# Narrow-expert activation: the PE step that folds the two partition halves and turns them to feature-major

A Trainium2 kernel in Tile, reviewed for correctness before it was run.

## The reference

~~~python
import math
import jax
import jax.numpy as jnp
from jax import lax
import numpy as np
D_MODEL = 1024
BATCH = 1
SEQ = 256
DEPTH = 2
N_MIXERS = 2
CONV_WIDTH = 3
N_HEADS = 8
HEAD_DIM = 64
V_DIM = 2 * HEAD_DIM
ROPE_THETA = 500000.0
ROT_DIM = HEAD_DIM // 4
Q_BLOCK = 128
D_FF = 2816
N_EXPERTS = 8
TOP_K = 2
D_FF_EXPERT = 3584
RMS_EPS = 1e-6
N_CONV_LAYERS = (DEPTH + 1) // 2
N_ATTN_LAYERS = DEPTH // 2
kernel_name = 'hybrid_shortconv_diffattn_moe_encoder'
def rmsnorm(x, g):
    xf = x.astype(jnp.float32)
    y = xf * lax.rsqrt(jnp.mean(xf * xf, axis=-1, keepdims=True) + RMS_EPS)
    return (y * g.astype(jnp.float32)).astype(x.dtype)
def swiglu(h, w1, w3, w2):
    return (jax.nn.silu(h @ w1) * (h @ w3)) @ w2
def short_conv_mixer(h, w_in, conv_w, w_out):
    S = h.shape[1]
    b_gate, c_gate, v = jnp.split(h @ w_in, 3, axis=-1)
    u = c_gate * v
    pad = CONV_WIDTH // 2
    up = jnp.pad(u, ((0, 0), (pad, pad), (0, 0)))
    conv = sum(up[:, j:j + S] * conv_w[j] for j in range(CONV_WIDTH))
    return (b_gate * conv) @ w_out
def rope_partial(t, cos, sin):
    half = ROT_DIM // 2
    t1 = t[..., :half]
    t2 = t[..., half:ROT_DIM]
    return jnp.concatenate([t1 * cos - t2 * sin, t2 * cos + t1 * sin, t[..., ROT_DIM:]], axis=-1)
def diff_attention(h, positions, w_in, q_norm, k_norm, lam_q1, lam_k1, lam_q2, lam_k2, subln, w_out, lambda_init):
    Bsz, S, _ = h.shape
    q, k, v = jnp.split(h @ w_in, 3, axis=-1)
    q = rmsnorm(q.reshape(Bsz, S, N_HEADS, 2, HEAD_DIM), q_norm)
    k = rmsnorm(k.reshape(Bsz, S, N_HEADS, 2, HEAD_DIM), k_norm)
    v = v.reshape(Bsz, S, N_HEADS, V_DIM)
    inv_freq = ROPE_THETA ** (-jnp.arange(0, ROT_DIM, 2, dtype=jnp.float32) / ROT_DIM)
    ang = positions.astype(jnp.float32)[..., None] * inv_freq
    cos = jnp.cos(ang)[:, :, None, None, :].astype(h.dtype)
    sin = jnp.sin(ang)[:, :, None, None, :].astype(h.dtype)
    q = rope_partial(q, cos, sin) * (HEAD_DIM ** -0.5)
    k = rope_partial(k, cos, sin)
    lam = (jnp.exp(jnp.sum(lam_q1.astype(jnp.float32) * lam_k1.astype(jnp.float32)))
           - jnp.exp(jnp.sum(lam_q2.astype(jnp.float32) * lam_k2.astype(jnp.float32)))
           + lambda_init)
    n_blk = S // Q_BLOCK
    qb = q.reshape(Bsz, n_blk, Q_BLOCK, N_HEADS, 2, HEAD_DIM).transpose(1, 0, 2, 3, 4, 5)
    def block(q_blk):
        s = jnp.einsum('bqhcd,bkhcd->bhcqk', q_blk, k).astype(jnp.float32)
        p = jax.nn.softmax(s, axis=-1)
        a = p[:, :, 0] - lam * p[:, :, 1]
        return jnp.einsum('bhqk,bkhe->bqhe', a.astype(v.dtype), v)
    o = lax.map(block, qb)
    o = o.transpose(1, 0, 2, 3, 4).reshape(Bsz, S, N_HEADS, V_DIM)
    o = rmsnorm(o, subln) * (1.0 - lambda_init)
    return o.reshape(Bsz, S, N_HEADS * V_DIM) @ w_out
def moe_swiglu(h, router, w1, w3, w2):
    Bsz, S, D = h.shape
    t = h.reshape(Bsz * S, D)
    logits = (t @ router).astype(jnp.float32)
    top_v, top_i = lax.top_k(logits, TOP_K)
    gates = jax.nn.softmax(top_v, axis=-1)
    combine = jnp.sum(jax.nn.one_hot(top_i, N_EXPERTS, dtype=jnp.float32) * gates[..., None], axis=1)
    out = jnp.zeros_like(t)
    for e in range(N_EXPERTS):
        out = out + combine[:, e:e + 1].astype(t.dtype) * swiglu(t, w1[e], w3[e], w2[e])
    return out.reshape(Bsz, S, D)
def setup_inputs(seed: int = 0) -> dict:
    key = jax.random.key(seed)
    ks = iter(jax.random.split(key, 32))
    D = D_MODEL
    QKV = 2 * N_HEADS * HEAD_DIM * 2 + N_HEADS * V_DIM
    def nrm(shape, scale):
        return jax.random.normal(next(ks), shape, jnp.float32) * scale
    def gain(shape):
        return 1.0 + 0.05 * jax.random.normal(next(ks), shape, jnp.float32)
    return {
        'x': jax.random.normal(next(ks), (BATCH, SEQ, D), jnp.float32),
        'positions': jnp.broadcast_to(jnp.arange(SEQ, dtype=jnp.int32), (BATCH, SEQ)),
        'norm_mix': gain((DEPTH, D)),
        'norm_ffn': gain((DEPTH, D)),
        'conv_in': nrm((N_CONV_LAYERS, D, 3 * D), D ** -0.5),
        'conv_w': nrm((N_CONV_LAYERS, CONV_WIDTH, D), CONV_WIDTH ** -0.5),
        'conv_out': nrm((N_CONV_LAYERS, D, D), D ** -0.5),
        'attn_in': nrm((N_ATTN_LAYERS, D, QKV), D ** -0.5),
        'q_norm': gain((N_ATTN_LAYERS, HEAD_DIM)),
        'k_norm': gain((N_ATTN_LAYERS, HEAD_DIM)),
        'lam_q1': nrm((N_ATTN_LAYERS, HEAD_DIM), 0.1),
        'lam_k1': nrm((N_ATTN_LAYERS, HEAD_DIM), 0.1),
        'lam_q2': nrm((N_ATTN_LAYERS, HEAD_DIM), 0.1),
        'lam_k2': nrm((N_ATTN_LAYERS, HEAD_DIM), 0.1),
        'subln': gain((N_ATTN_LAYERS, V_DIM)),
        'attn_out': nrm((N_ATTN_LAYERS, N_HEADS * V_DIM, D), (N_HEADS * V_DIM) ** -0.5),
        'ffn_w1': nrm((N_CONV_LAYERS, D, D_FF), D ** -0.5),
        'ffn_w3': nrm((N_CONV_LAYERS, D, D_FF), D ** -0.5),
        'ffn_w2': nrm((N_CONV_LAYERS, D_FF, D), D_FF ** -0.5),
        'router': nrm((N_ATTN_LAYERS, D, N_EXPERTS), D ** -0.5),
        'moe_w1': nrm((N_ATTN_LAYERS, N_EXPERTS, D, D_FF_EXPERT), D ** -0.5),
        'moe_w3': nrm((N_ATTN_LAYERS, N_EXPERTS, D, D_FF_EXPERT), D ** -0.5),
        'moe_w2': nrm((N_ATTN_LAYERS, N_EXPERTS, D_FF_EXPERT, D), D_FF_EXPERT ** -0.5),
    }
def reference(x, positions, norm_mix, norm_ffn, conv_in, conv_w, conv_out, attn_in, q_norm, k_norm,
              lam_q1, lam_k1, lam_q2, lam_k2, subln, attn_out, ffn_w1, ffn_w3, ffn_w2,
              router, moe_w1, moe_w3, moe_w2):
    for i in range(DEPTH):
        j = i // N_MIXERS
        h = rmsnorm(x, norm_mix[i])
        if i % N_MIXERS == 0:
            x = x + short_conv_mixer(h, conv_in[j], conv_w[j], conv_out[j])
        else:
            lambda_init = 0.8 - 0.6 * math.exp(-0.3 * i)
            x = x + diff_attention(h, positions, attn_in[j], q_norm[j], k_norm[j], lam_q1[j], lam_k1[j],
                                   lam_q2[j], lam_k2[j], subln[j], attn_out[j], lambda_init)
        h = rmsnorm(x, norm_ffn[i])
        f = i // 2
        if i % 2 == 0:
            x = x + swiglu(h, ffn_w1[f], ffn_w3[f], ffn_w2[f])
        else:
            x = x + moe_swiglu(h, router[f], moe_w1[f], moe_w3[f], moe_w2[f])
    return x
_drawn_inputs = setup_inputs
def setup_inputs(seed=0):
    import zlib
    import numpy as np
    out = dict(_drawn_inputs(seed))
    spreads = {}
    factors = {'lam_q1': 3.224, 'lam_k1': 8.0, 'lam_q2': 2.744, 'lam_k2': 5.128}
    for name, (base, spread) in spreads.items():
        noise = np.random.default_rng([zlib.crc32(name.encode()), seed]).standard_normal(out[name].shape)
        drawn = base * np.exp(spread * noise) if base else spread * noise
        out[name] = jnp.asarray(drawn.astype(out[name].dtype))
    for name, factor in factors.items():
        out[name] = (out[name] * factor).astype(out[name].dtype)
    return out
~~~

## The kernel before

This version passed the check below.

Parts that the change does not touch are left out, as marked.

~~~python
import math
from contextlib import ExitStack
import numpy as np
import concourse.bass as bass
import concourse.tile as tile
from concourse import mybir
from concourse.bass import ds
from concourse._compat import with_exitstack
F32 = mybir.dt.float32
F32R = mybir.dt.float32r
I32 = mybir.dt.int32
BF16 = mybir.dt.bfloat16
AF = mybir.ActivationFunctionType
OP = mybir.AluOpType
AX = mybir.AxisListType
ET = mybir.EngineType
PSUM = bass.MemoryType.PSUM
P = 128
D = 1024
KD = D // P
NT = 256
NB = NT // P
DFF = 2816
KF = DFF // P
NE = 8
DFE = 3584
KE = DFE // P
NH = 8
HD = 64
ROT = 16
THETA = 500000.0
EPS = 1e-6
LAMBDA_INIT = 0.8 - 0.6 * math.exp(-0.3 * 1)
UNIT = 2048
RAW = 7
SPL = 4
HIS = SPL + 1
GT = 15
GB = 3
HB = 1
NARROW = 64
ORDER = (0, 7, 1, 6, 2, 5, 3, 4)
WIDE = 4
# ... lines 44 to 58 left out
def kernel_body(ctx: ExitStack, tc: tile.TileContext, x_in, positions, norm_mix, norm_ffn, conv_in,
# ... lines 60 to 62 left out
    V, S, T = nc.vector, nc.scalar, nc.tensor
    const = ctx.enter_context(tc.tile_pool(name="const", bufs=1))
    small = ctx.enter_context(tc.tile_pool(name="small", bufs=2))
    rawp = ctx.enter_context(tc.tile_pool(name="raw", bufs=RAW))
    splp = ctx.enter_context(tc.tile_pool(name="spl", bufs=SPL))
    work = ctx.enter_context(tc.tile_pool(name="work", bufs=2))
    psum = ctx.enter_context(tc.tile_pool(name="psum", bufs=4, space=PSUM))
    def mm_bank(name="mm"):
        return psum.tile([P, 512], F32, name=name, tag="mm", bufs=4)
    def yd_bank(name="yd"):
        return psum.tile([P, 512], F32, name=name, tag="yd", bufs=2)
    def tp_bank(name="tp"):
        return psum.tile([P, 512], F32, name=name, tag="tp", bufs=2)
# ... lines 76 to 82 left out
    class Stream:
# ... lines 84 to 93 left out
        def dma_to(self, j):
            while self.nd <= min(j, len(self.units) - 1):
                src, nk, nf = self.units[self.nd]
                src = src()
                r = rawp.tile([P, UNIT], F32, name="raw", tag="raw")
# ... lines 99 to 105 left out
        def high_to(self, j):
            while self.nh <= min(j, len(self.units) - 1):
# ... lines 108 to 110 left out
                hi = splp.tile([P, UNIT], F32R, name="whi", tag="whi", bufs=HIS)
# ... lines 112 to 120 left out
        def split_to(self, j):
            while self.ns <= min(j, len(self.units) - 1):
# ... lines 123 to 126 left out
                lo = splp.tile([P, UNIT], F32R, name="wlo", tag="wlo", bufs=SPL)
# ... lines 128 to 155 left out
    FCH = [(c0, min(512, DFF - c0)) for c0 in range(0, DFF, 512)]
    FPARTS = [(0, 3), (3, len(FCH))]
# ... lines 158 to 168 left out
    ECH = DFE // 512
    LAG = 2
# ... lines 171 to 198 left out
    x = const.tile([P, NB, D], F32)
# ... lines 200 to 202 left out
    def load_gain(key, ap, row, eng=nc.gpsimd):
        g = work.tile([P, D], F32, name="gain", tag="gain", bufs=1)
# ... lines 205 to 207 left out
    hp = phases.enter_context(tc.tile_pool(name="hp", bufs=1))
    ph1 = ctx.enter_context(ExitStack())
    p1 = ph1.enter_context(tc.tile_pool(name="p1", bufs=1))
    p1s = ph1.enter_context(tc.tile_pool(name="p1s", bufs=1))
    jp = p1.tile([P, P], I32)
    nc.gpsimd.iota(jp, pattern=[[1, P]], base=0, channel_multiplier=-1)
    ident = const.tile([P, P], F32)
    V.tensor_scalar(ident, jp, 0.0, None, op0=OP.is_equal)
    nc.sync.dma_start(x[:, 0, :], xf[0])
    nc.sync.dma_start(x[:, 1, :], xf[1])
    load_gain("conv", norm_mix, 0, nc.sync)
    st.dma_to(4)
    rows = p1.tile([24, P], F32)
    nc.sync.dma_start(rows, conv_w.rearrange("o l (k p) -> (o l k) p", p=P))
    posi = p1s.tile([P, NB], I32)
    nc.sync.dma_start(posi, positions.rearrange("o (b p) -> p (o b)", p=P))
    rows2 = p1.tile([3 + KD, P], F32)
# ... lines 225 to 229 left out
    grot = p1s.tile([P, 2, ROT], F32)
    lams = p1.tile([P, 4, HD], F32)
# ... lines 232 to 235 left out
    rsb = p1s.tile([P, KD, NE], F32)
    nc.sync.dma_start(rsb, router[0].rearrange("(k p) e -> p k e", p=P))
    st.dma_to(RAW - 1)
    warm = const.tile([P, 1], F32)
    V.memset(warm, 0.0)
    S.activation(warm, warm, AF.Silu)
    slot1 = const.tile([P, P], F32)
    nc.gpsimd.iota(slot1, pattern=[[1, P]], base=1, channel_multiplier=0, allow_small_or_imprecise_dtypes=True)
    jme = p1s.tile([P, NE, NE], F32)
    nc.gpsimd.iota(jme, pattern=[[-1, NE], [1, NE]], base=0, channel_multiplier=0,
                   allow_small_or_imprecise_dtypes=True)
    lower = const.tile([P, NE, NE], F32)
    tri = const.tile([P, P], BF16)
    ones = const.tile([P, P], BF16)
    def rsqrt(m, n, out=None):
        def t_(name, dt=F32):
            return small.tile([P, n], dt, name=name, tag=f"{name}{n}")
# ... lines 253 to 277 left out
    def norm_begin():
        return work.tile([P, D], F32, name="y", tag="y"), small.tile([P, 2], F32, name="ss", tag="ss")
    def rstd_of(ss, out=None):
        m = small.tile([P, 1], F32, name="ms", tag="ms")
# ... lines 282 to 292 left out
    def transpose4(src, c0=0):
        tp = tp_bank()
        for c in range(4):
            T.transpose(tp[:, c * P:(c + 1) * P], src[:, (c0 + c) * P:(c0 + c + 1) * P], ident)
        return tp.rearrange("p (c t) -> p c t", c=4)
    def norm_T(b, hh, hl):
# ... lines 299 to 354 left out
    def hpair():
        return (hp.tile([P, KD, NT], F32R, name="hh", tag="hh"), hp.tile([P, KD, NT], F32R, name="hl", tag="hl"))
    later = prepare_attention(dict(nc=nc, V=V, S=S, T=T, const=const, p1s=p1s, posi=posi, grot=grot, lams=lams, rows2=rows2,
                                   ident=ident, tp_bank=tp_bank, rsb=rsb, jme=jme, lower=lower, jp=jp, tri=tri,
                                   ones=ones), got := {})
    def spare(n):
        for _ in range(n):
            next(later, None)
    with ph1:
# ... lines 364 to 370 left out
        tpc = tp_bank()
        T.transpose(tpc[:, 0:24], rows, ident[:24, :24])
        cw_col = const.tile([P, 24], F32)
        V.tensor_copy(cw_col, tpc[:, 0:24])
        def gtile():
            return (p1.tile([P, 4, NT], F32R, name="gh", tag="gh", bufs=GB),
                    p1.tile([P, 4, NT], F32R, name="gl", tag="gl", bufs=GB))
# ... lines 378 to 392 left out
        for j in range(4):
            pc = cproj(3 * j)
            csb = work.tile([P, 512], F32, name="csb", tag="w0")
# ... lines 396 to 398 left out
            u = work.tile([P, 2, NT], F32, name="u", tag="w1")
            V.tensor_tensor(u.rearrange("p m t -> p (m t)"), pv, csb, op=OP.mult)
            cv = work.tile([P, 2, NT], F32, name="cv", tag="w1")
# ... lines 402 to 408 left out
            z = work.tile([P, 2, NT], F32, name="z", tag="w0")
# ... lines 410 to 432 left out
        for part, (n0, n1) in enumerate(FPARTS):
# ... lines 434 to 438 left out
            def ffn_unit(b, i):
# ... lines 440 to 449 left out
                if which == 1:
                    s1b[b] = work.tile([P, 512], F32, name="s1", tag="w0")
                    S.activation(s1b[b][:, :cw], o, AF.Silu)
                    return
                g = work.tile([P, 512], F32, name="g", tag="w1")
# ... lines 455 to 457 left out
                for c in range(m):
                    T.transpose(tp[:, c * P:(c + 1) * P], g[:, c * P:(c + 1) * P], ident)
                if n not in gt:
                    gt[n] = gtile()
# ... lines 462 to 482 left out
    with ExitStack() as ph:
        p2 = ph.enter_context(tc.tile_pool(name="p2", bufs=1))
        qT = p2.tile([P, NH, NT], F32, name="qT")
        kT = p2.tile([P, NH, NT], F32, name="kT", tag="kT")
# ... lines 487 to 489 left out
        def qk_unit(b, i):
# ... lines 491 to 499 left out
            if name == "v":
                if j == 0:
                    vt[b] = work.tile([P, D], F32, name="vt", tag="y")
                S.activation(vt[b][:, j * 512:(j + 1) * 512], bank, AF.Copy)
                return
            if (name, b) == ("q", 0):
                ssd[j] = small.tile([P, 32], F32, name="ss32", tag="ss32")
            t = p2.tile([P, 8, HD], F32, name="qkn", tag="t2k", bufs=6)
            S.activation(t.rearrange("p a d -> p (a d)"), bank, AF.Copy)
            sq = work.tile([P, 8, HD], F32, name="sq", tag="w0")
# ... lines 510 to 513 left out
        def qk_norm(j):
            m = small.tile([P, 32], F32, name="m32", tag="m32")
            V.tensor_scalar(m, ssd[j], EPS, None, op0=OP.add)
            rstd = rsqrt(m, 32)
            H = ROT // 2
            for b in range(NB):
                for nm, o, (c, s) in (("q", 16 * b, rope_q), ("k", 16 * b + 8, rope_k)):
                    t = qkn[b, nm, j]
                    V.tensor_tensor(t, t, rstd[:, o:o + 8].unsqueeze(2).to_broadcast([P, 8, HD]), op=OP.mult)
                    rr = work.tile([P, 2, 8, ROT], F32, name="rot", tag="w0")
# ... lines 524 to 538 left out
        def scores(i):
            b, h = steps[i]
            nmx = small.tile([P, 2], F32, name="nmx", tag="nmx")
            p = p2.tile([P, 2, NT], F32, name="p", tag="t2k", bufs=6)
            sm = small.tile([P, 2], F32, name="sm", tag="sm", bufs=4)
            sc = [mm_bank("sc")[:, :NT], yd_bank("sc")[:, :NT]]
            for c in range(2):
                r = slice(c * HD, (c + 1) * HD)
                T.matmul(sc[c], lhsT=qT[r, h, tok(b)], rhs=kT[r, h, :], start=True, stop=True)
            for c in range(2):
                V.tensor_reduce(nmx[:, c:c + 1], sc[c], axis=AX.X, op=OP.max, negate=True)
                S.activation(p[:, c, :], sc[c], AF.Exp, bias=nmx[:, c:c + 1], accum_out=sm[:, c:c + 1])
            pr[i] = (p, sm)
        def weigh(i):
            p, sm = pr.pop(i)
            r = small.tile([P, 2], F32, name="r", tag="r", bufs=4)
            V.reciprocal(r, sm)
            w = small.tile([P, 1], F32, name="w", tag="w")
# ... lines 557 to 560 left out
        def weights_T(i):
            a, r = an.pop(i)
            tp = tp_bank()
            for kb in range(NB):
                T.transpose(tp[:, kb * P:(kb + 1) * P], a[:, kb * P:(kb + 1) * P], ident)
            aT = work.tile([P, NT], F32, name="aT", tag="w0")
            S.activation(aT, tp[:, :NT], AF.Copy)
            av[i] = (aT, r, tp)
        def attend(i):
# ... lines 570 to 576 left out
            if h % 4 == 0:
                osb[b, c] = work.tile([P, 4, P], F32, name="osb", tag="w1")
                oss[b, c] = small.tile([P, 4], F32, name="os", tag="os")
# ... lines 580 to 582 left out
            if h % 4 == 3:
                m = small.tile([P, 4], F32, name="m4", tag="m4")
# ... lines 585 to 641 left out
        rstdm = const.tile([P, NB], F32, name="rstdm")
        rstds = [rstdm[:, b:b + 1] for b in range(NB)]
        xt = p2.tile([P, NH, NT], F32, name="xt", tag="kT").rearrange("p h k -> p (h k)")
        logit = const.tile([P, NB, NE], F32, name="logit")
        sel1 = const.tile([P, NB, NE], F32, name="sel1")
        sel = const.tile([P, NB, NE], BF16, name="sel")
# ... lines 648 to 662 left out
        def rank_block(b):
# ... lines 664 to 666 left out
            gt = small.tile([P, NE, NE], F32, name="gt", tag="gt", bufs=2)
            eq = small.tile([P, NE, NE], F32, name="eq", tag="eq", bufs=2)
# ... lines 669 to 672 left out
            rank = small.tile([P, NE], F32, name="rank", tag="rank", bufs=2)
# ... lines 674 to 678 left out
        def routing(half):
            route_half(1, half)
            if half == 0:
                rank_block(0)
                rstd_of(nrm[0][1], rstds[0])
        down.last(1, 3, routing, True)
        rstd_of(nrm[1][1], rstds[1])
        rank_block(1)
        u0 += 4
    phases.close()
    p3 = ctx.enter_context(tc.tile_pool(name="p3", bufs=1))
    p3s = ctx.enter_context(tc.tile_pool(name="p3s", bufs=1))
    slotn = p3.tile([P, P], F32)
    nc.gpsimd.iota(slotn, pattern=[[0, 2], [1, NARROW]], base=1, channel_multiplier=0,
                   allow_small_or_imprecise_dtypes=True)
    eids = p3s.tile([P, NE], F32)
    nc.gpsimd.iota(eids, pattern=[[1, NE]], base=0, channel_multiplier=0, allow_small_or_imprecise_dtypes=True)
    hm = [nrm[b][0] for b in range(NB)]
    def bc(t):
        return t.unsqueeze(2).to_broadcast([P, NB, NE])
    def small2(name):
        return p3s.tile([P, NB], F32, name=name)
    def small8(name):
        return p3s.tile([P, NB, NE], F32, name=name)
    pp = tp_bank("pos")
    T.matmul(pp[:, 0:NE], lhsT=tri, rhs=sel[:, 0, :], start=True, stop=True)
    T.matmul(pp[:, NE:2 * NE], lhsT=ones, rhs=sel[:, 0, :], start=True, stop=False)
    T.matmul(pp[:, NE:2 * NE], lhsT=tri, rhs=sel[:, 1, :], start=False, stop=True)
    posm = small8("posm")
    V.scalar_tensor_tensor(posm, pp[:, :2 * NE].rearrange("p (b e) -> p b e", b=NB), 1.0, sel, op0=OP.add,
                           op1=OP.mult)
    def one_hot(e, slots, scale=None, table=None):
        table = posm if table is None else table
        pe = p3.tile([P, NB, P], F32, name="pe", tag="pe", bufs=2)
        for b in range(NB):
            if scale:
                late["V"] = V.tensor_scalar(pe[:, b, :], slots, table[:, b, e:e + 1], scale[b], op0=OP.is_equal,
                                            op1=OP.mult)
            else:
                V.tensor_scalar(pe[:, b, :], slots, table[:, b, e:e + 1], None, op0=OP.is_equal)
        return pe
    pending = []
    def in_units(n, fn):
        pending.append([n, fn])
    def unit_done():
        for p in pending[:]:
            p[0] -= 1
            if p[0] <= 0:
                pending.remove(p)
                p[1]()
    prep = []
    def some(gen):
        prep.append(gen)
        def go():
            for _ in range(5):
                while prep and next(prep[0], prep) is prep:
                    prep.pop(0)
            if prep:
                in_units(1, go)
        if len(prep) == 1:
            in_units(1, go)
    def flush():
        while pending:
            unit_done()
    def gather(pe, later=lambda n, fn: fn()):
        xh = p3.tile([P, KD, P], F32R, name="xh", tag="xh", bufs=2)
        xl = p3.tile([P, KD, P], F32R, name="xl", tag="xl")
        def part(q):
            tp = tp_bank()
            for c in range(4):
                k = 4 * q + c
                for b in range(NB):
                    T.matmul(tp[:, c * P:(c + 1) * P], lhsT=hm[b][:, k * P:(k + 1) * P], rhs=pe[:, b, :],
                             start=b == 0, stop=b == NB - 1)
            later(1, lambda: split(xh[:, 4 * q:4 * q + 4, :], xl[:, 4 * q:4 * q + 4, :],
                                   tp.rearrange("p (c t) -> p c t", c=4)))
        part(0)
        later(1, lambda: part(1))
        return xh, xl
    def gather_narrow(pe):
        xp = p3.tile([P, KD, P], F32R, name="xp", tag="xh", bufs=2)
        tp = tp_bank()
        for k in range(KD):
            for b in range(NB):
                T.matmul(tp[:, k * NARROW:(k + 1) * NARROW], lhsT=hm[b][:, k * P:(k + 1) * P], rhs=pe[:, b, :NARROW],
                         start=b == 0, stop=b == NB - 1)
        in_units(1, lambda: split(xp[:, :, :NARROW], xp[:, :, NARROW:], tp.rearrange("p (k t) -> p k t", k=KD)))
        return (xp,)
    comb = small8("comb")
    def gates():
        m1, m2 = small2("m1"), small2("m2")
        V.tensor_reduce(m1, logit, axis=AX.X, op=OP.max)
        yield
        rest = small8("rest")
        V.scalar_tensor_tensor(rest, sel1, -3.0e38, logit, op0=OP.mult, op1=OP.add)
        yield
        V.tensor_reduce(m2, rest, axis=AX.X, op=OP.max)
        yield
        dm = small2("dm")
        V.tensor_tensor(dm, m2, m1, op=OP.subtract)
        yield
        for _ in range(20):
            yield
        e2 = small2("e2")
        for b in range(NB):
            S.activation(e2[:, b:b + 1], dm[:, b:b + 1], AF.Exp, scale=rstds[b])
        g1 = small2("g1")
        V.tensor_scalar(g1, e2, 1.0, None, op0=OP.add)
        yield
        V.reciprocal(g1, g1)
        yield
        g2 = small2("g2")
        V.tensor_tensor(g2, e2, g1, op=OP.mult)
        yield
        sel2 = small8("sel2")
        V.tensor_tensor(sel2, sel, sel1, op=OP.subtract)
        yield
        V.tensor_tensor(comb, sel1, bc(g1), op=OP.mult)
        yield
        V.tensor_tensor(sel2, sel2, bc(g2), op=OP.mult)
        yield
        V.tensor_tensor(comb, comb, sel2, op=OP.add)
        yield
    over = p3s.tile([P, 1], I32, name="over")
    order_i = p3s.tile([P, NE], I32, name="order_i")
    chosen["tile"] = order_i
    posr, combr = small8("posr"), small8("combr")
    caps = p3s.tile([P, NE], F32, name="caps")
    def grid(name):
        return p3s.tile([P, NE, NE], F32, name=name)
    def rank_experts():
        cn = tp_bank("cnt")
        for b in range(NB):
            T.matmul(cn[:, :NE], lhsT=ones, rhs=sel[:, b, :], start=b == 0, stop=b == NB - 1)
        cnt = p3s.tile([P, NE], F32, name="cnt")
        V.tensor_copy(cnt, cn[:, :NE])
        yield
        key = p3s.tile([P, NE], F32, name="key")
        V.tensor_copy(key, cnt)
        yield
        V.memset(key[:, 0:1], float(4 * NT))
        yield
        kj = key[:, None, :].to_broadcast([P, NE, NE])
        ke = key.unsqueeze(2).to_broadcast([P, NE, NE])
        eq, more = grid("eqc"), grid("more")
        V.tensor_tensor(eq, kj, ke, op=OP.is_equal)
        yield
        V.tensor_tensor(more, kj, ke, op=OP.is_gt)
        yield
        V.tensor_tensor(eq, eq, lower, op=OP.mult)
        yield
        V.tensor_tensor(more, more, eq, op=OP.add)
        yield
        rank = p3s.tile([P, NE], F32, name="rankc")
        V.tensor_reduce(rank, more, axis=AX.X, op=OP.add)
        yield
        V.tensor_scalar(caps, rank, WIDE - 0.5, float(P - NARROW), op0=OP.is_lt, op1=OP.mult)
        yield
        V.tensor_scalar(caps, caps, float(NARROW), None, op0=OP.add)
        yield
        at = p3s.tile([P, NE], F32, name="at")
        for i, r in enumerate(ORDER):
            V.memset(at[:, i:i + 1], float(r))
            yield
        move = grid("move")
        V.tensor_tensor(move, at.unsqueeze(2).to_broadcast([P, NE, NE]), rank[:, None, :].to_broadcast([P, NE, NE]),
                        op=OP.is_equal)
        yield
        V.tensor_tensor(eq, move, eids[:, None, :].to_broadcast([P, NE, NE]), op=OP.mult)
        yield
        order_f = p3s.tile([P, NE], F32, name="order_f")
        V.tensor_reduce(order_f, eq, axis=AX.X, op=OP.add)
        yield
        V.tensor_copy(order_i, order_f)
        yield
        for t, r in ((posm, posr), (comb, combr)):
            for b in range(NB):
                V.tensor_tensor(eq, move, t[:, b, None, :].to_broadcast([P, NE, NE]), op=OP.mult)
                yield
                V.tensor_reduce(r[:, b, :], eq, axis=AX.X, op=OP.add)
                yield
        V.tensor_tensor(cnt, cnt, caps, op=OP.subtract)
        yield
        top = p3s.tile([P, 1], F32, name="top")
        V.tensor_reduce(top, cnt, axis=AX.X, op=OP.max)
        yield
        V.tensor_scalar(top, top, 0.0, None, op0=OP.is_gt)
        yield
        V.tensor_copy(over, top)
        yield
    def route_back(pe, e, table, later=lambda n, fn: fn()):
        tp = tp_bank()
        for b in range(NB):
            T.transpose(tp[:, b * P:(b + 1) * P], pe[:, b, :], ident)
        for b in range(NB):
            T.matmul(tp[:, NB * P:NB * P + 1], lhsT=pe[:, b, :], rhs=table[:, b, e:e + 1], start=b == 0,
                     stop=b == NB - 1)
        pT = p3.tile([P, NT], F32R, name="pT", tag="pT", bufs=2)
        gate = p3s.tile([P, 1], F32, name="gate", tag="gate", bufs=2)
        def out():
            S.activation(pT, tp[:, :NT], AF.Copy)
            V.tensor_copy(gate, tp[:, NT:NT + 1])
        later(1, out)
        return pT, gate
    def activate(h1, h3):
        g = work.tile([P, 512], F32, name="g", tag="w1")
        V.tensor_tensor(g, h3, h1, op=OP.mult)
        parts = (p3.tile([P, 4, P], F32R, name="gh3", tag="g3", bufs=GT),
                 p3.tile([P, 4, P], F32R, name="gl3", tag="g3", bufs=GT))
        def turn():
            tp = transpose4(g)
            in_units(1, lambda: split(*parts, tp))
        in_units(SPL, turn)
        return parts
    def activate_narrow(h1, h3):
        gp = p3.tile([P, 4, P], F32R, name="gp", tag="g3", bufs=GT)
        half = 4 * NARROW
        def turn():
            tp = tp_bank()
            for i, h in enumerate((h1, h3)):
                for c in range(4):
                    o = (4 * i + c) * NARROW
                    T.matmul(tp[:, o:o + NARROW], lhsT=h[:, c * P:(c + 1) * P], rhs=fold, start=True, stop=True)
            s1 = work.tile([P, half], F32, name="s1n", tag="w1")
            g = work.tile([P, half], F32, name="gn", tag="w1")
            def gated():
                S.activation(s1, tp[:, :half], AF.Silu)
                V.tensor_tensor(g, tp[:, half:], s1, op=OP.mult)
                in_units(SPL, lambda: split(gp[:, :, :NARROW], gp[:, :, NARROW:],
                                            g.rearrange("p (c t) -> p c t", c=4)))
            in_units(1, gated)
        in_units(2, turn)
        return (gp,)
    def stage(s, u0, xs, gt, hooks=(), then=None):
        narrow = xs is not None and len(xs) == 1
        hooks = dict(hooks)
        full = slice(0, P)
        made = {}
        u = u0
        yb = []
        def down(n):
            nonlocal u
            if gt is None:
                return
            if n == 0:
                yb.extend([yd_bank("y0"), yd_bank("y1")])
            for i in range(2):
                end = (n, i) == (ECH - 1, 1)
                if end and then:
                    for half in range(2):
                        proj([yb[half]], chunked(gt, 4 * n + 2 * i), s.get(u), full, False, True, half * 512, 512)
                        then(half, yb[half])
                else:
                    proj(yb, chunked(gt, 4 * n + 2 * i), s.get(u), full, n + i == 0, end)
                u += 1
                s.release()
                unit_done()
        for n in range(ECH):
            if xs is not None:
                h1, h3 = mm_bank("h1"), mm_bank("h3")
                for which, bank in ((1, h1), (3, h3)):
                    for half in range(2):
                        proj([bank], whole(xs, 4 * half), s.get(u), full, half == 0, half == 1)
                        u += 1
                        if which == 1 and half == 1:
                            s1 = work.tile([P, 512], F32, name="s1", tag="w0")
                            S.activation(s1, h1, AF.Copy if narrow else AF.Silu)
                        if which == 3 and half == 1:
                            if narrow:
                                s3 = work.tile([P, 512], F32, name="s3", tag="w0")
                                S.activation(s3, h3, AF.Copy)
                                made[n] = activate_narrow(s1, s3)
                            else:
                                made[n] = activate(s1, h3)
                        s.release()
                        unit_done()
                        at = (n, 2 * (which // 3) + half)
                        if at in hooks:
                            hooks[at]()
            if n >= LAG:
                down(n - LAG)
        for n in range(ECH - LAG, ECH):
            down(n)
        return u, made, yb
    class Back:
        def __init__(self, pT, gate):
            self.pT, self.gate = pT, gate
            self.yh = work.tile([P, D], F32R, name="yh", tag="gain", bufs=1)
            self.yl = p3.tile([P, D], F32R, name="yl", tag="yl")
        def scale(self, i, bank):
            c = slice(i * 512, (i + 1) * 512)
            S.activation(self.yh[:, c], bank, AF.Copy, scale=self.gate)
            V.scalar_tensor_tensor(self.yl[:, c], bank, self.gate, self.yh[:, c].bitcast(F32), op0=OP.mult,
                                   op1=OP.subtract)
        def scatter(self, b, i, bank_of=yd_bank, store=False):
            c = slice(i * 512, (i + 1) * 512)
            bank = bank_of("sct")
            T.matmul(bank, lhsT=self.pT[:, tok(b)], rhs=self.yh[:, c], start=True, stop=False)
            T.matmul(bank, lhsT=self.pT[:, tok(b)], rhs=self.yl[:, c], start=False, stop=True)
            V.tensor_tensor(x[:, b, c], bank, x[:, b, c], op=OP.add)
            if store:
                nc.sync.dma_start(outf[b][:, c], x[:, b, c])
    pe = one_hot(0, slot1, rstds)
    with tc.issue_after(late["S"].ins), tc.issue_after(late["V"].ins):
        st.release()
    xs = gather(pe)
    with tc.issue_after(late["S"].ins), tc.issue_after(late["V"].ins):
        st.release()
        st.release()
    for b in range(NB):
        S.activation(hm[b], hm[b], AF.Copy, scale=rstds[b])
    pe = one_hot(0, slot1)
    fold = p3.tile([P, P], F32, name="fold")[:, :NARROW]
    V.tensor_tensor(fold, ident[:, :NARROW], ident[:, NARROW:], op=OP.add)
    last = None
    def is_wide(e):
        return ORDER[e] < WIDE
    backs = {}
    gt, last = None, None
    with tc.manual_schedule(engines={ET.PE, ET.Activation, ET.DVE}):
        for e in range(NE + 1):
            box = {}
            def back(b, last=last, bank_of=yd_bank):
                if last is not None:
                    for i in range(2):
                        last.scatter(b, i, bank_of)
            def early(e=e):
                if e == 0:
                    some(gates())
                    some(rank_experts())
            def hot(e=e, pe=pe):
                backs[e] = route_back(pe, e, combr, in_units)
                if e + 1 < NE:
                    box["pe"] = one_hot(e + 1, slot1 if is_wide(e + 1) else slotn, table=posr)
            def ahead(e=e):
                if e + 1 < NE:
                    box["x"] = gather(box["pe"], in_units) if is_wide(e + 1) else gather_narrow(box["pe"])
            def final(half, bank, box=box):
                if half == 0:
                    box["y"] = Back(*backs.pop(NE - 1))
                box["y"].scale(half, bank)
                for b in range(NB):
                    box["y"].scatter(b, half, mm_bank, store=True)
            if e == NE:
                in_units(4, lambda: back(0, bank_of=mm_bank))
                in_units(6, lambda: back(1, bank_of=mm_bank))
            u0, gt, yb = stage(st, u0, xs, gt, {(0, 0): early, (0, 3): lambda: back(0), (1, 3): lambda: back(1),
                                                (4, 0): hot, (5, 1): ahead}, final if e == NE else None)
            if 0 < e < NE:
                last = Back(*backs.pop(e - 1))
                for i in range(2):
                    last.scale(i, yb[i])
            pe, xs = box.get("pe"), box.get("x")
    flag = nc.values_load(over[0:1, 0:1], min_val=0, max_val=1)
    with tc.If(flag > 0):
        V.tensor_tensor(posm, posm, caps[:, None, :].to_broadcast([P, NB, NE]), op=OP.subtract)
        with tc.For_i(0, 2, 1):
            with tc.For_i(0, NE, 1) as ei:
                w1e = moe_w1[0, ds(ei, 1)].rearrange("o k f -> (o k) f")
                w3e = moe_w3[0, ds(ei, 1)].rearrange("o k f -> (o k) f")
                w2e = moe_w2[0, ds(ei, 1)].rearrange("o k f -> (o k) f")
                s2 = Stream(stage_units((w1e, w3e), None) + stage_units((), w2e))
                pe2 = one_hot(0, slot1)
                xs2 = gather(pe2)
                pT2, gate2 = route_back(pe2, 0, comb)
                u2, gt2, _ = stage(s2, 0, xs2, None)
                flush()
                _, _, yb2 = stage(s2, u2, None, gt2)
                y2 = Back(pT2, gate2)
                for i in range(2):
                    y2.scale(i, yb2[i])
                for b in range(NB):
                    for i in range(2):
                        y2.scatter(b, i)
                for t in (posm, comb):
                    sh = p3s.tile([P, NB, NE], F32, name="sh", tag="sh")
                    V.tensor_copy(sh, t)
                    V.tensor_copy(t[:, :, 0:NE - 1], sh[:, :, 1:NE])
                    V.tensor_copy(t[:, :, NE - 1:NE], sh[:, :, 0:1])
            V.tensor_scalar(posm, posm, -float(P), None, op0=OP.add)
        for b in range(NB):
            nc.sync.dma_start(outf[b], x[:, b, :])
def prepare_attention(g, got):
    nc, V, S, T = g["nc"], g["V"], g["S"], g["T"]
    rsb, jme, lower, jp, tri, ones = (g[n] for n in ("rsb", "jme", "lower", "jp", "tri", "ones"))
    p1, const, posi, grot, lams, rows2 = g["p1s"], g["const"], g["posi"], g["grot"], g["lams"], g["rows2"]
    H = ROT // 2
    freq = p1.tile([P, H], F32, name="freq")
    for i in range(H):
        V.memset(freq[:, i:i + 1], float(np.float32(THETA ** (-2 * i / ROT))))
    yield
    posf = p1.tile([P, NB], F32, name="posf")
    V.tensor_copy(posf, posi)
    yield
    def t16(name):
        return p1.tile([P, NB, H], F32, name=name)
    ang = t16("ang")
    V.tensor_tensor(ang, posf.unsqueeze(2).to_broadcast([P, NB, H]),
                    freq[:, None, :].to_broadcast([P, NB, H]), op=OP.mult)
    yield
    a1r = p1.tile([P, NB, H], F32R, name="a1r")
    V.tensor_copy(a1r, ang)
    yield
    a1 = a1r.bitcast(F32)
    a2 = t16("a2")
    V.tensor_tensor(a2, ang, a1, op=OP.subtract)
    turns = t16("turns")
    V.memset(turns, 0.0)
    yield
    it = p1.tile([P, NB, H], I32, name="it")
    ft, r = t16("ft"), t16("r")
    def whole(t):
        V.tensor_copy(it, t)
        yield
        V.tensor_copy(ft, it)
        yield
        V.tensor_tensor(t, t, ft, op=OP.subtract)
        yield
    for c in _turn_parts(6):
        for a in (a1, a2):
            V.tensor_scalar(r, a, c, None, op0=OP.mult)
            yield
            yield from whole(r)
# ... lines 1102 to 1124 left out
    for i in range(2):
        c = const.tile([P, NB, ROT], F32, name=f"cos{i}")
        s = const.tile([P, NB, ROT], F32, name=f"sin{i}")
# ... lines 1128 to 1140 left out
    R = rows2.shape[0]
    T.transpose(tp[:, 0:R], rows2, g["ident"][:R, :R])
    gcol2 = const.tile([P, R], F32, name="gcol2")
    V.tensor_copy(gcol2, tp[:, 0:R])
    yield
    rg = const.tile([P, KD, NE], F32, name="rg")
# ... lines 1147 to 1154 left out
    gsub = const.tile([P, 1], F32, name="gsub")
    V.tensor_scalar(gsub, gcol2[:, 2:3], 1.0 - LAMBDA_INIT, None, op0=OP.mult)
    yield
    lj = p1.tile([P, HD], F32, name="lj")
    ls = p1.tile([P, 2], F32, name="ls")
# ... lines 1160 to 1163 left out
    le = p1.tile([P, 2], F32, name="le")
    S.activation(le, ls, AF.Exp)
    neglam = const.tile([P, 1], F32, name="neglam")
# ... lines 1167 to 1171 left out
_INS = ['x', 'positions', 'norm_mix', 'norm_ffn', 'conv_in', 'conv_w', 'conv_out', 'attn_in', 'q_norm', 'k_norm',
        'lam_q1', 'lam_k1', 'lam_q2', 'lam_k2', 'subln', 'attn_out', 'ffn_w1', 'ffn_w3', 'ffn_w2', 'router',
        'moe_w1', 'moe_w3', 'moe_w2']
_OUTS = [((1, 256, 1024), 'float32')]
def kernel(**inputs):
# ... lines 1177 to 1182 left out
    for name in _INS:
        a = np.ascontiguousarray(inputs[name])
        arrays[f"in_{name}_dram"] = a
        args.append(nc.dram_tensor(f"in_{name}_dram", a.shape, _mybir.dt.from_np(a.dtype), kind="ExternalInput").ap())
    for i, (shape, dtype) in enumerate(_OUTS):
        dt = _mybir.dt.from_np(np.dtype(dtype))
        args.append(nc.dram_tensor(f"out_{i}_dram", shape, dt, kind="ExternalOutput").ap())
# ... lines 1190 to 1194 left out
~~~

## The change

For a narrow expert, partitions 0-63 of h1 and h3 hold the high-part products of 64 tokens, and partitions 64-127 hold the low-part products of the same tokens. The activation needs their sum in transposed layout. The change replaces the full fp32 multiplication by the `fold` matrix with two PE transposes of 64 rows each, accumulated into the same 64 PSUM columns. The aim is to keep the sum in fp32 while using the cheaper transpose mode in place of an ordinary fp32 matmul.

~~~diff
--- before.py
+++ after.py
@@ -897,9 +897,11 @@
             tp = tp_bank()
             for i, h in enumerate((h1, h3)):
                 for c in range(4):
                     o = (4 * i + c) * NARROW
-                    T.matmul(tp[:, o:o + NARROW], lhsT=h[:, c * P:(c + 1) * P], rhs=fold, start=True, stop=True)
+                    for r in range(2):
+                        T.matmul(tp[:, o:o + NARROW], lhsT=h[r * NARROW:(r + 1) * NARROW, c * P:(c + 1) * P],
+                                 rhs=ident[r * NARROW:(r + 1) * NARROW, r * NARROW:(r + 1) * NARROW], start=r == 0, stop=r == 1, is_transpose=True)
             s1 = work.tile([P, half], F32, name="s1n", tag="w1")
             g = work.tile([P, half], F32, name="gn", tag="w1")
             def gated():
                 S.activation(s1, tp[:, :half], AF.Silu)
~~~

## The check

The check is the build for the chip, then a run in the instruction-level simulator with its race detector on. The run must end, and the outputs must be finite and agree with the reference within bounds. The ways it can end:

A. it passes
B. a data race: two accesses to the same memory (SBUF, PSUM or DRAM) that nothing orders, a PSUM bank conflict among them
C. a semaphore race: a wait that different increments can meet, or an increment or clear that is not ordered with a wait and can change what the wait sees
D. deadlock or hang: instructions wait on each other for ever, whether the build finds the cycle, the simulator stops, or the run times out
E. NaN or inf turns up in an output or on the way
F. wrong values: finite, but they differ from the reference by more than the check allows
G. a read of memory that was never written or still holds another tile's data, or an access out of bounds
H. the build refuses the kernel: no space, an operand or instruction that the hardware rules do not allow, or a check of the builder such as low-precision accumulation
I. the chip stops the program with an error

## The review, before the run

**Algebra and shapes.** The old operand was `fold = ident[:, :64] + ident[:, 64:]`, so the old result was h[0:64].T + h[64:128].T.
- The new pair takes `lhsT=h[r*64:(r+1)*64, c*P:(c+1)*P]`, shape [64, 128], with the diagonal block `ident[r*64:(r+1)*64, r*64:(r+1)*64]`, shape [64, 64]. The output is [128, 64].
- For r=1 the block is still an identity, because row and column offsets match. An off-diagonal block would have been zero.
- The operand order agrees with the existing `T.transpose(tpc[:, 0:24], rows, ident[:24, :24])`: data of K rows, a K×K identity, output [128, K].
- `o` runs 0, 64, ..., 448 over i in 0..1 and c in 0..3. All 512 columns of the bank are therefore written before `tp[:, :half]` and `tp[:, half:]` are read.

**Operand rules.** Both operands start at partition 0, or both at 64, with 64 rows. `scores` already runs fp32 matmuls on these row slices. h (`s1`, `s3`), `ident` and `tp` are all F32, so the transpose requirement that output dtype equal input dtype holds. The output starts at partition 0 and stays in one 2 KiB bank.

**Accumulation bits.** There are 16 instructions in sequence on PE, in code order under `manual_schedule`. Each `r == 0` has start=True, which clears the bits of the whole bank and sets those of its own 64 columns. The `r == 1` of the same columns follows directly and finds them set. The next group's start clears the finished group's bits but not its data, and nothing accumulates there again. No two groups are open at once.

**Does a transpose add?** This is the place that deserves the least trust. If start=False on a transpose were ignored, only the low-part half would survive and every narrow expert would be badly wrong. The Trainium skill's PSUM page limits "never accumulates" to transposes of 1- or 2-byte elements, and says an fp32 transpose did set its written bit. All operands here are 4 bytes wide, so the second transpose should add. A builder check that insists on start and stop for a transpose is possible, but nothing shown states one.

**Row tiles on one bank.** r=0 uses array rows 0-63 and r=1 uses rows 64-127, and both write the same bank and quadrants. The same PSUM page warns that overlapping writes from different row tiles to one bank can collide. `scores` places its two row halves in separate banks, `mm_bank("sc")` and `yd_bank("sc")`. Here safety rests on the dependency tracker ordering same-bank writes within one tile, or on the detector accepting PE program order. The two writes overlap exactly in `tp`, so the dependency is at least visible to the tracker. This is the second doubt.

**Buffers.**
- `tp` comes from the two-slot "tp" tag. Its readers, the Silu and the multiply in `gated`, are unchanged and depend on the final writes.
- `s1` and `s3` share the two-slot `w0` tag. Each is fully written as [128, 512] by an `AF.Copy` before `activate_narrow`. `turn` is still queued with `in_units(2, turn)`, so the lifetime of h does not change and no new slot cycle appears.
- `ident` lives in the `const` pool for the whole kernel.
- `fold` is still written and never read, which is only waste.
- No explicit semaphores are touched. Every added PE instruction has dependencies generated as before.

**Numerics.** Each transpose passes one fp32 value per output, and PSUM adds two values in fp32. That matches the old fold, whose other products were zeros. No new source of NaN or inf appears.

**Other paths.** Wide experts use `activate` and are untouched. The overflow branch passes two-part `xs2`, so `narrow` is false there.

Chances: A 0.50, B 0.14, C 0.01, D 0.02, E 0.01, F 0.16, G 0.02, H 0.12, I 0.02.

Forecast: A

## The result

The version failed with a data race.

~~~text
PsumBankConflict: PSUM bank conflict (core 0): PE WRITE(tp_4925) and the earlier PE WRITE(tp_4925) both use PSUM bank 0, partitions 0-31, and nothing orders them: the earlier instruction is PE instruction #2617 and engine PE is only synchronized with PE instructions through #2588. PSUM collision: two Tensor Engine matmuls from different row tiles (stationary operands at SBUF partitions 0 and 64, tiling mode 64x128) write the same PSUM bank quadrant (partitions 0-127 and 0-127) without ordering. The PE array runs different row tiles of one tiling mode concurrently; on trn2 this is NRT error 1004 (PSUM_COLLISION) at 4 or more fp32 columns per matmul and silently wrong sums at 1-2 columns. Order the two with a semaphore wait, or put them on different banks. (neuron-cc's scheduler fences such pairs, in a pass concourse does not run; Tile serializes the accesses to each PSUM bank.)
Prior Instruction I-4926 :  PE Matmult wait:S[Activation_49]>=366 out=[dt.float32@tp_4925_set:[[512, 128], [1, 64]]] in=[dt.float32@ident_85_set:[[128, 64], [1, 64]], dt.float32@s1_4863_set:[[512, 64], [1, 128]]] start_tensor_calc=True stop_tensor_calc=False is_transpose=True tile_size=(64, 128) tile_position=(0, 0) 
Current Instruction I-4927 :  PE Matmult out=[dt.float32@tp_4925_set:[[512, 128], [1, 64]]] in=[dt.float32@ident_85_set+8256:[[128, 64], [1, 64]], dt.float32@s1_4863_set+32768:[[512, 64], [1, 128]]] start_tensor_calc=False stop_tensor_calc=True is_transpose=True tile_size=(64, 128) tile_position=(64, 0) 
~~~

## The repair

A later version passed the same check. Against the failing version:

~~~diff
--- before.py
+++ after.py
@@ -110,19 +110,19 @@
                 _, nk, nf = self.units[i]
                 hi = splp.tile([P, UNIT], F32R, name="whi", tag="whi", bufs=HIS)
                 for c in self.pieces(i):
                     S.activation(hi[:, c], self.raw[i][:, c], AF.Copy)
                 self.high[i] = hi
                 self.nh += 1
         def pieces(self, i):
             _, nk, nf = self.units[i]
             n = nk * nf
-            step = n if i >= self.whole else n // 2
+            step = n if self.whole <= i < len(self.units) - 1 else n // 2
             return [slice(c, c + step) for c in range(0, n, step)]
         def split_to(self, j):
             while self.ns <= min(j, len(self.units) - 1):
                 i = self.ns
                 self.high_to(i)
                 _, nk, nf = self.units[i]
                 r, hi = self.raw.pop(i), self.high.pop(i)
                 lo = splp.tile([P, UNIT], F32R, name="wlo", tag="wlo", bufs=SPL)
                 for c in self.pieces(i):
@@ -892,52 +892,44 @@
         return parts
     def activate_narrow(h1, h3):
         gp = p3.tile([P, 4, P], F32R, name="gp", tag="g3", bufs=GT)
         half = 4 * NARROW
         def turn():
             tp = tp_bank()
             for i, h in enumerate((h1, h3)):
                 for c in range(4):
                     o = (4 * i + c) * NARROW
-                    for r in range(2):
-                        T.matmul(tp[:, o:o + NARROW], lhsT=h[r * NARROW:(r + 1) * NARROW, c * P:(c + 1) * P],
-                                 rhs=ident[r * NARROW:(r + 1) * NARROW, r * NARROW:(r + 1) * NARROW], start=r == 0, stop=r == 1, is_transpose=True)
+                    T.matmul(tp[:, o:o + NARROW], lhsT=h[:, c * P:(c + 1) * P], rhs=fold, start=True, stop=True)
             s1 = work.tile([P, half], F32, name="s1n", tag="w1")
             g = work.tile([P, half], F32, name="gn", tag="w1")
             def gated():
                 S.activation(s1, tp[:, :half], AF.Silu)
                 V.tensor_tensor(g, tp[:, half:], s1, op=OP.mult)
                 in_units(SPL, lambda: split(gp[:, :, :NARROW], gp[:, :, NARROW:],
                                             g.rearrange("p (c t) -> p c t", c=4)))
             in_units(1, gated)
         in_units(2, turn)
         return (gp,)
-    def stage(s, u0, xs, gt, hooks=(), then=None):
+    def stage(s, u0, xs, gt, hooks=(), bank_of=yd_bank):
         narrow = xs is not None and len(xs) == 1
         hooks = dict(hooks)
         full = slice(0, P)
         made = {}
         u = u0
         yb = []
         def down(n):
             nonlocal u
             if gt is None:
                 return
             if n == 0:
-                yb.extend([yd_bank("y0"), yd_bank("y1")])
+                yb.extend([bank_of("y0"), bank_of("y1")])
             for i in range(2):
-                end = (n, i) == (ECH - 1, 1)
-                if end and then:
-                    for half in range(2):
-                        proj([yb[half]], chunked(gt, 4 * n + 2 * i), s.get(u), full, False, True, half * 512, 512)
-                        then(half, yb[half])
-                else:
-                    proj(yb, chunked(gt, 4 * n + 2 * i), s.get(u), full, n + i == 0, end)
+                proj(yb, chunked(gt, 4 * n + 2 * i), s.get(u), full, n + i == 0, (n, i) == (ECH - 1, 1))
                 u += 1
                 s.release()
                 unit_done()
         for n in range(ECH):
             if xs is not None:
                 h1, h3 = mm_bank("h1"), mm_bank("h3")
                 for which, bank in ((1, h1), (3, h3)):
                     for half in range(2):
                         proj([bank], whole(xs, 4 * half), s.get(u), full, half == 0, half == 1)
@@ -957,35 +949,39 @@
                         at = (n, 2 * (which // 3) + half)
                         if at in hooks:
                             hooks[at]()
             if n >= LAG:
                 down(n - LAG)
         for n in range(ECH - LAG, ECH):
             down(n)
         return u, made, yb
     class Back:
-        def __init__(self, pT, gate):
+        def __init__(self, pT, gate, final=False):
             self.pT, self.gate = pT, gate
-            self.yh = work.tile([P, D], F32R, name="yh", tag="gain", bufs=1)
-            self.yl = p3.tile([P, D], F32R, name="yl", tag="yl")
+            if final:
+                self.y = [[p3.tile([P, 512], F32R, name=f"y{k}7", tag="g3", bufs=GT) for k in "hl"] for _ in range(2)]
+                return
+            yh = work.tile([P, D], F32R, name="yh", tag="gain", bufs=1)
+            yl = p3.tile([P, D], F32R, name="yl", tag="yl")
+            self.y = [[t[:, i * 512:(i + 1) * 512] for t in (yh, yl)] for i in range(2)]
         def scale(self, i, bank):
+            yh, yl = self.y[i]
+            S.activation(yh, bank, AF.Copy, scale=self.gate)
+            V.scalar_tensor_tensor(yl, bank, self.gate, yh.bitcast(F32), op0=OP.mult, op1=OP.subtract)
+        def spread(self, b, i, bank, first=True, last=True):
+            yh, yl = self.y[i]
+            T.matmul(bank, lhsT=self.pT[:, tok(b)], rhs=yh, start=first, stop=False)
+            T.matmul(bank, lhsT=self.pT[:, tok(b)], rhs=yl, start=False, stop=last)
+        def scatter(self, b, i):
             c = slice(i * 512, (i + 1) * 512)
-            S.activation(self.yh[:, c], bank, AF.Copy, scale=self.gate)
-            V.scalar_tensor_tensor(self.yl[:, c], bank, self.gate, self.yh[:, c].bitcast(F32), op0=OP.mult,
-                                   op1=OP.subtract)
-        def scatter(self, b, i, bank_of=yd_bank, store=False):
-            c = slice(i * 512, (i + 1) * 512)
-            bank = bank_of("sct")
-            T.matmul(bank, lhsT=self.pT[:, tok(b)], rhs=self.yh[:, c], start=True, stop=False)
-            T.matmul(bank, lhsT=self.pT[:, tok(b)], rhs=self.yl[:, c], start=False, stop=True)
+            bank = yd_bank("sct")
+            self.spread(b, i, bank)
             V.tensor_tensor(x[:, b, c], bank, x[:, b, c], op=OP.add)
-            if store:
-                nc.sync.dma_start(outf[b][:, c], x[:, b, c])
     pe = one_hot(0, slot1, rstds)
     with tc.issue_after(late["S"].ins), tc.issue_after(late["V"].ins):
         st.release()
     xs = gather(pe)
     with tc.issue_after(late["S"].ins), tc.issue_after(late["V"].ins):
         st.release()
         st.release()
     for b in range(NB):
         S.activation(hm[b], hm[b], AF.Copy, scale=rstds[b])
@@ -994,44 +990,53 @@
     V.tensor_tensor(fold, ident[:, :NARROW], ident[:, NARROW:], op=OP.add)
     last = None
     def is_wide(e):
         return ORDER[e] < WIDE
     backs = {}
     gt, last = None, None
     with tc.manual_schedule(engines={ET.PE, ET.Activation, ET.DVE}):
         for e in range(NE + 1):
             box = {}
-            def back(b, last=last, bank_of=yd_bank):
+            def back(b, last=last):
                 if last is not None:
                     for i in range(2):
-                        last.scatter(b, i, bank_of)
+                        last.scatter(b, i)
             def early(e=e):
                 if e == 0:
                     some(gates())
                     some(rank_experts())
             def hot(e=e, pe=pe):
                 backs[e] = route_back(pe, e, combr, in_units)
                 if e + 1 < NE:
                     box["pe"] = one_hot(e + 1, slot1 if is_wide(e + 1) else slotn, table=posr)
             def ahead(e=e):
                 if e + 1 < NE:
                     box["x"] = gather(box["pe"], in_units) if is_wide(e + 1) else gather_narrow(box["pe"])
-            def final(half, bank, box=box):
-                if half == 0:
-                    box["y"] = Back(*backs.pop(NE - 1))
-                box["y"].scale(half, bank)
-                for b in range(NB):
-                    box["y"].scatter(b, half, mm_bank, store=True)
+            ends = {}
+            def spread_first(b, last=last, ends=ends):
+                for i in range(2):
+                    ends[b, i] = mm_bank("end")
+                    last.spread(b, i, ends[b, i], last=False)
             if e == NE:
-                in_units(4, lambda: back(0, bank_of=mm_bank))
-                in_units(6, lambda: back(1, bank_of=mm_bank))
+                in_units(4, lambda: spread_first(0))
+                in_units(6, lambda: spread_first(1))
             u0, gt, yb = stage(st, u0, xs, gt, {(0, 0): early, (0, 3): lambda: back(0), (1, 3): lambda: back(1),
-                                                (4, 0): hot, (5, 1): ahead}, final if e == NE else None)
+                                                (4, 0): hot, (5, 1): ahead}, tp_bank if e == NE else yd_bank)
+            if e == NE:
+                end = Back(*backs.pop(NE - 1), final=True)
+                for i in range(2):
+                    end.scale(i, yb[i])
+                for i in range(2):
+                    c = slice(i * 512, (i + 1) * 512)
+                    for b in range(NB):
+                        end.spread(b, i, ends[b, i], first=False)
+                        V.tensor_tensor(x[:, b, c], ends[b, i], x[:, b, c], op=OP.add)
+                        nc.sync.dma_start(outf[b][:, c], x[:, b, c])
             if 0 < e < NE:
                 last = Back(*backs.pop(e - 1))
                 for i in range(2):
                     last.scale(i, yb[i])
             pe, xs = box.get("pe"), box.get("x")
     flag = nc.values_load(over[0:1, 0:1], min_val=0, max_val=1)
     with tc.If(flag > 0):
         V.tensor_tensor(posm, posm, caps[:, None, :].to_broadcast([P, NB, NE]), op=OP.subtract)
         with tc.For_i(0, 2, 1):
~~~

## Which parts matter

Each of these was run through the same check:

- only the part of the repair at lines 119 to 119 (from `step = n if i >= self.whole else n // 2`) of the failing version: failed with a data race, as before
- only the part of the repair at lines 901 to 903 (from `for r in range(2):`) of the failing version: passed the check

## Why

**The lines at fault.** In `activate_narrow`, the change replaced one K=128 matmul per 64-column slice with two K=64 transposes. The loop `for r in range(2):` gives `lhsT=h[r * NARROW:(r + 1) * NARROW, c * P:(c + 1) * P]`. The first stationary operand therefore starts at SBUF partition 0 and the second at partition 64. Both write `tp[:, o:o + NARROW]`, on all 128 output partitions.

**How the message comes about.** With 64 rows the PE uses tiling mode 64x128, and the two instructions get `tile_position=(0, 0)` and `tile_position=(64, 0)`. The message states that the array runs different row tiles of one mode concurrently. Issue order on PE therefore does not keep their PSUM writes apart in time, and the second instruction must not start writing that bank until the first has finished.

The offsets identify the pair.
- `s1_4863_set+32768` is 64 rows of 512 elements, so it is row 64, column 0.
- `ident_85_set+8256` is 64·128 + 64, so it is row 64, column 64.
- Both outputs start at offset 0 of `tp_4925`.

I-4926 is therefore i=0, c=0, r=0 of one call of `turn`, and I-4927 is r=1 of the same slice.

I-4927 carries no wait. PE is synchronised with its own instructions only through #2588, while the earlier write is #2617. Both touch bank 0 across all quadrants, so the check reports a PSUM bank conflict.

By the same reading, r=1 of one slice and r=0 of the next also use different row tiles on that bank, although their columns are disjoint. The run stopped before reaching that pair.

**What removes it.** The part at lines 901 to 903 alone passed. It restores `T.matmul(tp[:, o:o + NARROW], lhsT=h[:, c * P:(c + 1) * P], rhs=fold, start=True, stop=True)`. The stationary operand now spans all 128 partitions, so the two halves are summed inside one full-height contraction. There is one row tile, one write per column slice, and no second write to order.

This is a cure: the concurrent writers are gone, rather than hidden from the detector. `fold` was still built in the failing version, so nothing else was needed.

**What has nothing to do with it.** The `step = n if self.whole <= i < len(self.units) - 1 else n // 2` line was run alone and failed with the race as before. The rework of `stage`, `Back`, `spread`, `spread_first` and the final stores was not run by itself. Since lines 901 to 903 pass without it, it is not needed for this fault.

**What is not settled.** The message says that Tile serializes the accesses to each PSUM bank, yet this pair got no wait. The block runs under `tc.manual_schedule(engines={ET.PE, ET.Activation, ET.DVE})`, but no run shows whether that is the reason.

The run also ended before any value was compared. Whether an fp32 `is_transpose` matmul with start=False really adds is therefore untested here. Keeping the two transposes and putting a semaphore wait at every change of row tile, between slices as well as within one, is a possible cure if the transpose adds. Another is to give each row half its own bank, copy one to SBUF and add the other to it. Neither was run.

## On a chip

Yes, harm is to be expected: the Trainium skill's PSUM page reports that two TensorE writes from different row tiles of one tiling mode into one bank and quadrant raise error 1004 at 4 or more fp32 columns per matmul, and each write here has 64. The tool message says the same. Neither states that the measurement used transpose mode, so that last step is an inference.

## The review in hindsight

The review found the right place and then let it go. Under "Row tiles on one bank" it named array rows 0-63 and 64-127, the shared bank and the contrast with `scores`. It then wrote: "The two writes overlap exactly in `tp`, so the dependency is at least visible to the tracker." It kept this as "the second doubt", but leaned towards a visible dependency becoming an emitted wait. No line of the kernel shows such a wait between these two instructions of one engine.

The earlier step "The `r == 1` of the same columns follows directly and finds them set" rested on program order on PE, taken to mean that one write ends before the next begins. By the tool message that does not hold for stationary operands in different row tiles of one tiling mode.

The code already showed the hazard. Both `lhsT` slices have 64 rows, at partitions 0 and 64, with one destination `tp[:, o:o + NARROW]` and no wait written in the block. `scores` keeps its two row halves in `mm_bank("sc")` and `yd_bank("sc")`. Only the absence of a generated wait could not be read off the code, and that question deserved more than 0.14.

The least trust went instead to whether an fp32 transpose adds, a question the run never reached. The algebra, operand offsets and buffer lifetimes are not contradicted by anything in the runs.

## What to carry to other kernels

When a contraction is split along partitions into several shorter matmuls, read the start partition of each stationary operand: different row tiles of one tiling mode can run concurrently on the PE, so program order does not keep their PSUM writes apart. Writing such pieces into one bank and quadrant, even to disjoint columns, needs a real wait or an explicit drain between them, and an automatic dependency tracker should not be assumed to emit a wait for two matmuls on the PE. A single full-height contraction, such as the product with `fold`, avoids the question.
